# A change to a kernel

A Trainium2 kernel in Tile. Each change is traced through the code before it is run; then its result is given, and at the end why.

## The inputs

From the reference program:

~~~python
D_MODEL = 1024
BATCH = 1
SEQ = 128
DEPTH = 2
DEC_BATCH = 1
DEC_SEQ = 512
PAST_LEN = 128
GRID_W = 64
N_EVEN = (DEPTH + 1) // 2
N_ODD = DEPTH // 2
EPS = 1e-6
POOL_WIDTH = D_MODEL // 2
POOL_GROUPS = 4
POOL_GROUP_DIM = POOL_WIDTH // POOL_GROUPS
POOL_WINDOWS = (2, 4, 8, 16)
CONV_WIDTH = D_MODEL // 2
CONV_K = 3
EVEN_IN = POOL_WIDTH + 3 * CONV_WIDTH
EVEN_OUT = POOL_WIDTH + CONV_WIDTH
HEAD_DIM = 128
N_HEADS = D_MODEL // HEAD_DIM
N_KV_HEADS = N_HEADS // 4
QKV_WIDTH = (N_HEADS + 2 * N_KV_HEADS) * HEAD_DIM
Q_BLOCK = 128
ROPE_THETA = 10000.0
AXIS_DIM = HEAD_DIM // 2
D_FF = ((8 * D_MODEL // 3 + 255) // 256) * 256
kernel_name = "hybrid_pool_conv_gqa_diffusion_step"
_drawn_inputs = setup_inputs
def setup_inputs(seed: int = 0) -> dict:
    key = jax.random.key(seed)
    ks = jax.random.split(key, 24)
    nrm = lambda k, shape, s: jax.random.normal(k, shape, jnp.float32) * s
    return {
        "x_prompt": nrm(ks[0], (BATCH, SEQ, D_MODEL), 1.0),
        "x_sample": nrm(ks[1], (DEC_BATCH, DEC_SEQ, D_MODEL), 1.0),
        "cache_k": nrm(ks[2], (DEC_BATCH, N_ODD, PAST_LEN, N_KV_HEADS, HEAD_DIM), 1.0),
        "cache_v": nrm(ks[3], (DEC_BATCH, N_ODD, PAST_LEN, N_KV_HEADS, HEAD_DIM), 1.0),
        "c": nrm(ks[4], (DEC_BATCH, D_MODEL), 1.0),
        "c_ctx": nrm(ks[5], (D_MODEL,), 1.0),
        "w_ada": nrm(ks[6], (DEPTH, D_MODEL, 6 * D_MODEL), 0.5 * D_MODEL ** -0.5),
        "b_ada": nrm(ks[7], (DEPTH, 6 * D_MODEL), 0.02),
        "norm_g": 1.0 + nrm(ks[8], (DEPTH, 2, D_MODEL), 0.02),
        "w_in_even": nrm(ks[9], (N_EVEN, D_MODEL, EVEN_IN), D_MODEL ** -0.5),
        "pool_w": nrm(ks[10], (N_EVEN, POOL_GROUPS, POOL_GROUP_DIM, POOL_GROUP_DIM), POOL_GROUP_DIM ** -0.5),
        "pool_scale": 1.0 + nrm(ks[11], (N_EVEN, POOL_WIDTH), 0.02),
        "conv_w": nrm(ks[12], (N_EVEN, CONV_K, CONV_WIDTH), CONV_K ** -0.5),
        "conv_b": nrm(ks[13], (N_EVEN, CONV_WIDTH), 0.02),
        "w_out_even": nrm(ks[14], (N_EVEN, EVEN_OUT, D_MODEL), EVEN_OUT ** -0.5),
        "w_qkv": nrm(ks[15], (N_ODD, D_MODEL, QKV_WIDTH), D_MODEL ** -0.5),
        "q_gain": 1.0 + nrm(ks[16], (N_ODD, HEAD_DIM), 0.02),
        "k_gain": 1.0 + nrm(ks[17], (N_ODD, HEAD_DIM), 0.02),
        "w_o": nrm(ks[18], (N_ODD, N_HEADS * HEAD_DIM, D_MODEL), (N_HEADS * HEAD_DIM) ** -0.5),
        "w_ffn_in": nrm(ks[19], (DEPTH, D_MODEL, 2 * D_FF), D_MODEL ** -0.5),
        "w_ffn_out": nrm(ks[20], (DEPTH, D_FF, D_MODEL), D_FF ** -0.5),
        "final_g": 1.0 + nrm(ks[21], (D_MODEL,), 0.02),
    }
def setup_inputs(seed=0):
    import zlib
    import numpy as np
    out = dict(_drawn_inputs(seed))
    spreads = {}
    factors = {'cache_k': 8.0,
     'cache_v': 6.512,
     'pool_scale': 8.0,
     'conv_b': 8.0,
     'q_gain': 8.0,
     'k_gain': 8.189,
     'final_g': 7.473}
    for name, (base, spread) in spreads.items():
        noise = np.random.default_rng([zlib.crc32(name.encode()), seed]).standard_normal(out[name].shape)
        drawn = base * np.exp(spread * noise) if base else spread * noise
        out[name] = __import__('jax').numpy.asarray(drawn.astype(out[name].dtype))
    for name, factor in factors.items():
        out[name] = (out[name] * factor).astype(out[name].dtype)
    return out
~~~

## The kernel

This version passes the check below. Parts that the changes do not touch are left out, as marked.

~~~python
from contextlib import ExitStack
import numpy as np
import concourse.bass as bass
import concourse.tile as tile
from concourse import mybir
from concourse._compat import with_exitstack
F32 = mybir.dt.float32
F32R = mybir.dt.float32r
AF = mybir.ActivationFunctionType
ALU = mybir.AluOpType
AX = mybir.AxisListType
P = 128
D = 1024
KB = D // P
CTX = 128
LAT = 512
T = CTX + LAT
HT = T // 2
TX = T + 2
DFF = 2816
FB = DFF // P
HEADS = 8
KVH = 2
EPS = 1e-6
SM = P**-0.5
WC = 256
GROUPS = ((0, 8), (8, 16), (16, 22))
WINDOWS = (2, 4, 8, 16)
PAD = 8
UL = PAD + CTX + PAD + LAT + PAD
S_C = 0
S_NG = 16
S_PS = 48
S_CW = 52
S_CB = 64
S_QG = 68
S_KG = 69
S_FG = 70
S_BA = 78
NS = S_BA + 96
C_ID = 0
C_SEL = 128
C_EDGE = 130
NC = C_EDGE + 4 * 32
# ... lines 45 to 67 left out
):
    nc = tc.nc
    V, S, G, PE = nc.vector, nc.scalar, nc.gpsimd, nc.tensor
    pers = ctx.enter_context(tc.tile_pool(name="pers", bufs=1))
    wpool = ctx.enter_context(tc.tile_pool(name="wpool", bufs=2))
    tpool = ctx.enter_context(tc.tile_pool(name="tpool", bufs=8))
    psum = ctx.enter_context(tc.tile_pool(name="psum", bufs=3, space=bass.MemoryType.PSUM))
    ps_turn = [0, 3]
    def ps_tile(name, at=None):
        if at is None:
            at = ps_turn[0] % ps_turn[1]
            ps_turn[0] += 1
        return psum.tile([P, 2, 512], F32, tag=f"mm{at}", bufs=1, name=name)
    def ps_small(name):
        return psum.tile([P, 512], F32, tag="one", bufs=2, name=name)
    def tmp(name):
        return tpool.tile([P, UL], F32, tag="t", name=name)
    x = pers.tile([P, KB, T], F32, name="x")
    bufA = (pers.tile([P, KB, TX], F32R, name="ah"), pers.tile([P, KB, TX], F32R, name="al"))
    bufB = (pers.tile([P, KB, TX], F32R, name="bh"), pers.tile([P, KB, TX], F32R, name="bl"))
    sm = pers.tile([P, NS], F32, name="sm")
    kc = pers.tile([P, NC], F32, name="kc")
    ones = pers.tile([P, P], F32, name="ones")
    epst = pers.tile([P, 1], F32, name="epst")
    mod = [pers.tile([P, 48, 2], F32, name=f"mod{l}") for l in range(2)]
    sc = {(l, n): pers.tile([P, KB, 2], F32, name=f"sc{l}{n}") for l in range(2) for n in range(2)}
    rstd = pers.tile([P, T], F32, name="rstd")
    silc = pers.tile([P, KB, 2], F32, name="silc")
    shr = pers.tile([P, KB, 4], F32R, name="shr")
    ident = kc[:, C_ID : C_ID + P]
    def edge(g):
        return kc[:, C_EDGE + 32 * g : C_EDGE + 32 * g + 32].rearrange("p (s e c) -> p s e c", s=2, e=2)
    SEG = ((0, 0, CTX), (1, CTX, T))
    THREE = ((0, 0), (0, 1), (1, 0))
    def halves(ap):
        return ap.rearrange("p (a b) -> p a b", a=2)
    def flat(ps):
        return ps.rearrange("p a b -> p (a b)")
    def pmain(ps):
        return ps[:, :, 0:HT]
    def bias(ev, cond):
        return ev[:, T + cond : T + cond + 1]
    def pair(dst, src, how=lambda a: a, eng=V):
        h, l = how(dst[0]), how(dst[1])
        S.activation(h, src, AF.Copy)
        eng.tensor_tensor(out=l, in0=src, in1=h.bitcast(F32), op=ALU.subtract)
    class Pipe:
        def __init__(self):
            self.due, self.now = [], 0
        def later(self, n, fn):
            self.due.append((self.now + n, fn))
        def run_due(self):
            ready = [f for d, f in self.due if d <= self.now]
            self.due = [(d, f) for d, f in self.due if d > self.now]
            for f in ready:
                f()
        def step(self, mm=None, post=None):
            self.now += 1
            if mm:
                mm()
            self.run_due()
            if post:
                post()
    pipe = Pipe()
    class Stream:
        eng = V
        def __init__(self, jobs):
            self.jobs, self.raw, self.parts = jobs, {}, {}
            self.loaded = self.done = self.at = 0
        def load(self, upto, cut=False):
            while self.loaded < min(upto, len(self.jobs)):
                src, name, _ = self.jobs[self.loaded]
                raw = wpool.tile([P] + list(src.shape[1:]), F32, tag="raw", name=f"raw_{name}")
                for h in range(2 if cut else 1):
                    part = slice(P * h, P * h + P) if cut else slice(None)
                    nc.sync.dma_start(raw[:, :, part], src[:, :, part])
                self.raw[self.loaded] = raw
                self.loaded += 1
        def split(self, upto, ahead=True):
            while self.done <= min(upto, 2 * len(self.jobs) - 1):
                i, half = divmod(self.done, 2)
                self.load(i + 1)
                name, view = self.jobs[i][1:]
                src = view(self.raw[i], half)
                self.parts[self.done] = tuple(
                    wpool.tile([P] + list(src.shape[1:]), F32R, tag=t, bufs=3, name=f"{t}_{name}_{half}") for t in ("wh", "wl")
                )
                pair(self.parts[self.done], src, eng=self.eng)
                if half and ahead:
                    self.load(i + 3)
                self.done += 1
        def next(self):
            p = self.at
            self.at += 1
            self.split(self.at)
            return self.parts.pop(p)
    def block_mm(ps, w, rhs, kn, ext=False, mcol=0, k0=0, ks=None):
        cols = slice(mcol * P, mcol * P + P)
        span = ((0, 0, HT), (1, HT, TX if ext else T))
        for k in ks or range(kn):
            for a, b in THREE:
                for h, lo, hi in span:
# ... lines 170 to 175 left out
                    )
    def ada_pe(ch, acc, quarters):
        for q in quarters:
            raw = ada_raw.pop(0)
            for j in range(2):
                k = 2 * q + j
                PE.matmul(acc[0:2, :], silc[:, k, :], raw[:, j, :], start=k == 0, stop=k == KB - 1)
    def ada_row(ch, acc):
        row = tmp(f"row_{ch}")[0:2, 0:512]
        S.activation(row, acc[0:2, :], AF.Copy)
        return row
    def ada_turn(ch, row):
        ps = ps_small(f"adat_{ch}")
        for b in range(4):
            PE.matmul(
                ps[:, 2 * b : 2 * b + 2],
                row[:, b * P : b * P + P],
                kc[0:2, C_SEL : C_SEL + 2],
                start=True,
                stop=True,
            )
        ada_done(0, 4 * ch, ps[:, 0:8].rearrange("p (b c) -> p b c", c=2))
    class AdaDve:
        def __init__(self, jobs):
            self.todo = [(l, b0, n, b) for l, b0, n in jobs for b in range(n)]
            self.at, self.raw = 0, []
        def load(self):
            at = self.at + len(self.raw)
            if at < len(self.todo):
                raw = p1.tile([P, D], F32, tag="araw", bufs=6, name=f"rawa_{at}")
                nc.sync.dma_start(raw, wada[at])
                self.raw.append(raw)
        def run(self, rows, hold=True):
            for _ in range(rows):
# ... lines 210 to 216 left out
                if b == 0:
                    self.got = p1.tile([P, 8, 2, 2], F32, tag="got", bufs=2, name=f"got_{l}_{b0}")
# ... lines 219 to 237 left out
                self.load()
    def ada_done(l, b0, got):
        n = got.shape[1]
        V.tensor_tensor(
            out=mod[l][:, b0 : b0 + n, :],
            in0=got,
            in1=sm[:, S_BA + 48 * l + b0 : S_BA + 48 * l + b0 + n, None].broadcast_to((P, n, 2)),
            op=ALU.add,
        )
        part, k0 = divmod(b0, 8)
        if part in (1, 4):
            g0 = S_NG + 8 * (2 * l + part // 3) + k0
            V.scalar_tensor_tensor(
                out=sc[l, part // 3][:, k0 : k0 + n, :],
                in0=mod[l][:, b0 : b0 + n, :],
                scalar=1.0,
                in1=sm[:, g0 : g0 + n, None].broadcast_to((P, n, 2)),
                op0=ALU.add,
                op1=ALU.mult,
            )
        known.add((l, part, k0 + n))
    known = set()
    class Norm:
        def __init__(self, name):
            self.name = name
            self.acc = tmp(f"ssq_{name}")
            self.n = 0
        def add(self, k, eng=None, cols=slice(0, T), pool_only=False):
            if pool_only and k > 1:
                sq = self.sq
            else:
                sq = self.sq = tmp(f"sq_{self.name}_{k}") if k else self.acc
            if pool_only:
                G.tensor_tensor(out=sq[:, cols], in0=x[:, k, cols], in1=x[:, k, cols], op=ALU.mult)
            else:
                S.activation(sq[:, cols], x[:, k, cols], AF.Square)
            if k:
                (eng or G).tensor_tensor(out=self.acc[:, cols], in0=self.acc[:, cols], in1=sq[:, cols], op=ALU.add)
        def finish(self, hs=(0, 1), small=False):
            if small:
                for h in hs:
                    rsqrt_of(self.acc, rstd, self.name, 1, (h,), ps_small(f"ms_{self.name}_{h}"))
            else:
                rsqrt_of(self.acc, rstd, self.name, 1, hs)
    def log_exp_tables():
        tc.keep_in_program_order(S.preload_act_table_set("natural_log_exp_and_others"))
    def rsqrt_of(acc, out, name, f, hs=(0, 1), one=None):
        ps = ps_tile(f"ms_{name}_{hs[0]}") if one is None else one[:, None, :]
        a, b = hs[0] * HT, hs[-1] * HT + HT
        for i, h in enumerate(hs):
            PE.matmul(ps[:, i, 0:HT], ones, acc[:, h * HT : h * HT + HT], start=True, stop=True)
        ms = ps[:, 0 : len(hs), 0:HT]
        y = tmp(f"y_{name}_{hs[0]}")
        def cut(t):
            return t[:, a:b].rearrange("p (a b) -> p a b", a=len(hs))
        S.activation(cut(y), ms, AF.Ln, bias=epst, scale=float(f))
        S.activation(y[:, a:b], y[:, a:b], AF.Exp, scale=-0.5)
        S.activation(acc[:, a:b], y[:, a:b], AF.Square)
        V.scalar_tensor_tensor(out=cut(acc), in0=ms, scalar=EPS / f, in1=cut(acc), op0=ALU.add, op1=ALU.mult)
        V.tensor_scalar(acc[:, a:b], acc[:, a:b], -0.5 * f, 1.5, op0=ALU.mult, op1=ALU.add)
        V.tensor_tensor(out=out[:, a:b], in0=y[:, a:b], in1=acc[:, a:b], op=ALU.mult)
    def prep(k, dst, l, n):
        assert (l, 3 * n + 1, 4 if (l, 3 * n + 1, 4) in known and k < 4 else 8) in known
        h, lo = dst
        s = sc[l, n]
        for c, a, b in SEG:
            S.activation(h[:, k, a:b], x[:, k, a:b], AF.Identity, scale=s[:, k, c : c + 1])
        for c, a, b in SEG:
            V.scalar_tensor_tensor(
                out=lo[:, k, a:b],
                in0=x[:, k, a:b],
                scalar=s[:, k, c : c + 1],
                in1=h[:, k, a:b].bitcast(F32),
                op0=ALU.mult,
                op1=ALU.subtract,
            )
    def prep_shift(dst, l, n):
        assert (l, 3 * n, 8) in known
        h, lo = dst
        sh = mod[l][:, 24 * n : 24 * n + 8, :]
        V.tensor_copy(h[:, :, T:TX], sh)
        V.tensor_tensor(out=lo[:, :, T:TX], in0=sh, in1=h[:, :, T:TX].bitcast(F32), op=ALU.subtract)
    def residual(ps, m, l, gate0, hs=(0, 1)):
        assert (l, gate0 // 8, 8) in known
        g = mod[l]
        for c, h, a, b, lo in ((0, 0, 0, CTX, 0), (1, 0, CTX, HT, CTX), (1, 1, 0, HT, HT)):
            if h in hs:
                xs = x[:, m, lo : lo + b - a]
                V.scalar_tensor_tensor(
                    out=xs, in0=ps[:, h, a:b], scalar=g[:, gate0 + m, c : c + 1], in1=xs, op0=ALU.mult, op1=ALU.add
                )
    def scaled_main(ps, name):
        ev = tmp(name)
        V.tensor_tensor(out=halves(ev[:, 0:T]), in0=pmain(ps), in1=halves(rstd), op=ALU.mult)
        return ev
    def scaled(ps, name):
        ev = scaled_main(ps, name)
        S.activation(ev[:, T:TX], ps[:, 1, HT : HT + 2], AF.Copy)
        return ev
    def shifted(ev):
        for c, a, b in SEG:
            S.activation(ev[:, a:b], ev[:, a:b], AF.Identity, bias=bias(ev, c))
        return ev
    def by_cols(raw, half):
        n = raw.shape[2] // 2
        return raw[:, :, half * n : half * n + n]
    def w_jobs():
# ... lines 345 to 348 left out
        for l in range(2):
            if l:
                for t in range(6):
                    yield wqkv[t], f"qkv{t}", by_cols
                for t in range(4):
                    yield wo[t], f"wo{t}", by_cols
            for gi, (f0, f1) in enumerate(GROUPS):
                for t in range(f0, f1):
                    yield wfi[l, t], f"fi{l}_{t}", by_cols
                for t in range(4):
                    yield wfo[l, t, :, f0:f1, :], f"fo{l}_{gi}_{t}", by_cols
    ws = Stream(list(w_jobs()))
    def project(name, rhs, kn, n, done, ext=False, each=None, start=0):
        for i in range(start, n):
            ps = ps_tile(f"{name}_{i}")
            w = ws.next()
            if each:
                each(i)
            pipe.step(lambda: block_mm(ps, w, rhs, kn, ext=ext), lambda: done(i, ps))
    def updater(l, gate0, nrm, then):
        def done(k, ps):
            residual(ps, k, l, gate0)
            prep(k, *then)
            nrm.add(k)
            if k == KB - 1:
                prep_shift(*then)
                log_exp_tables()
                pipe.later(1, nrm.finish)
        return done
    def ffn(l, xin, hid, each=None, last=None):
        def part_a(j, psa):
            ea = scaled(psa, f"ea{l}_{j}")
            for c, a, b in SEG:
                S.activation(ea[:, a:b], ea[:, a:b], AF.Silu, bias=bias(ea, c))
            return ea
        def part_b(j, ea, psb):
            eb = scaled(psb, f"eb{l}_{j}")
            for c, a, b in SEG:
                V.scalar_tensor_tensor(
                    out=ea[:, a:b], in0=eb[:, a:b], scalar=bias(eb, c), in1=ea[:, a:b], op0=ALU.add, op1=ALU.mult
                )
            pair(hid, ea[:, 0:T], lambda t: t[:, j, 0:T])
        for gi, (f0, f1) in enumerate(GROUPS):
            held = {}
            def in_done(i, ps):
                j, b = divmod(i, 2)
                if b:
                    part_b(j, held.pop(j), ps)
                else:
                    held[j] = part_a(j, ps)
            project(f"fi{l}_{gi}", xin, KB, 2 * (f1 - f0), in_done, ext=True, each=each)
            if gi < len(GROUPS) - 1:
                project(f"fo{l}_{gi}", hid, f1 - f0, KB, lambda k, ps: residual(ps, k, l, 40), each=each)
            else:
                last(f1 - f0)
    nc.sync.dma_start(sm, small)
    with tc.tile_pool(name="pool1", bufs=1) as p1:
        silb = p1.tile([P, 2, D], F32, tag="silb", name="silb")
        junk = p1.tile([P, 512], F32, tag="junk", name="junk")
        ada_raw = []
        def ada_load(ch):
            for q in range(4):
                raw = p1.tile([P, 2, 512], F32, tag="araw", bufs=6, name=f"raw_ada{ch}_{q}")
                nc.sync.dma_start(raw, wada0[(ch + 1) // 2 if ch < 3 else 2, q])
                ada_raw.append(raw)
        startup = ExitStack()
        startup.enter_context(tc.manual_schedule())
        ada = AdaDve(
            [(0, 4, 4)] + [(0, 8 * p, 8) for p in (2, 4, 3, 5)] + [(1, 8 * p, 8) for p in (1, 0, 2, 4, 3, 5)]
        )
        ada_load(2)
        nc.sync.dma_start(kc, konst)
        nc.sync.dma_start(x[:, 0:4, :], xT[:, 0:4, :])
        ada_load(3)
        ws.load(1, cut=True)
        nc.sync.dma_start(x[:, 4:8, :], xT[:, 4:8, :])
        nc.sync.dma_start(silb, crows[None].broadcast_to((P, 2, D)))
        ada.load()
        ada.load()
        ada_load(0)
        ada.load()
        ada.load()
        ws.load(2, cut=True)
        ws.load(3)
        G.memset(ones, 1.0 / D)
        G.memset(epst, EPS)
        S.activation(silc, sm[:, S_C : S_C + 16].rearrange("p (k c) -> p k c", c=2), AF.Silu)
        nrm = Norm("a0")
        first = [ps_tile(f"pi_{m}") for m in range(3)]
        def first_mm(m, ks):
            block_mm(first[m], ws.parts[m], bufA, KB, ks=ks)
        acc = {ch: ps_small(f"adap_{ch}") for ch in (2, 3)}
        ada_pe(2, acc[2], range(4))
        row = ada_row(2, acc[2])
        ada_pe(3, acc[3], range(1))
        ada_turn(2, row)
        ada_pe(3, acc[3], range(1, 4))
        for k in range(4):
            nrm.add(k, pool_only=True)
        prep(0, bufA, 0, 0)
        prep(1, bufA, 0, 0)
        prep(2, bufA, 0, 0)
        ws.split(0, ahead=False)
        row = ada_row(3, acc[3])
        prep(3, bufA, 0, 0)
        ws.split(1, ahead=False)
        first_mm(0, range(0, 2))
        ada_turn(3, row)
# ... lines 457 to 460 left out
        S.activation(silb, silb, AF.Silu)
        for k in range(4, 8):
            nrm.add(k)
        first_mm(0, range(4, 8))
        first_mm(1, range(4, 8))
        ada.run(3, hold=False)
        ws.split(2, ahead=False)
        ada.run(1, hold=False)
        S.preload_act_table_set("natural_log_exp_and_others")
        acc = ps_small("adap_0")
        ada_pe(0, acc, range(4))
        row = ada_row(0, acc)
        nrm.finish((0,), small=True)
        first_mm(2, range(0, 1))
        ada_turn(0, row)
        first_mm(2, range(1, 3))
        prep_shift(bufA, 0, 0)
        for b, t in enumerate(bufA):
            V.tensor_copy(shr[:, :, 2 * b : 2 * b + 2], t[:, :, T:TX].bitcast(F32))
        nrm.finish((1,), small=True)
        fev = [scaled_main(first[m], f"ev_{m}") for m in range(1)]
        def first_bias(m):
            pb = ps_small(f"fbias_{m}")
            for k in range(KB):
                for i in range(2):
                    PE.matmul(
                        pb[0:4, 0:P],
                        shr[:, k, :],
                        ws.parts[m][i][:, k, :],
                        start=k == 0 and i == 0,
                        stop=k == KB - 1 and i == 1,
                    )
            row = tmp(f"frow_{m}")[0:4, 0:P]
            S.activation(row, pb[0:4, 0:P], AF.Copy)
            return row
        def first_turn(m, row):
            pb = ps_small(f"fturn_{m}")
            PE.matmul(pb[:, 0:2], row, kc[0:4, C_SEL : C_SEL + 2], start=True, stop=True)
            S.activation(fev[m][:, T:TX], pb[:, 0:2], AF.Copy)
        first_mm(2, range(3, 5))
        row = first_bias(0)
        ws.split(3, ahead=False)
        fev.append(scaled_main(first[1], "ev_1"))
        first_mm(2, range(5, 8))
        fev.append(scaled_main(first[2], "ev_2"))
        first_turn(0, row)
        row = first_bias(1)
        ws.split(4, ahead=False)
        rows = [row, first_bias(2)]
        for m in (1, 2):
            first_turn(m, rows[m - 1])
        startup.close()
        pwr = tmp("pwr")[:, 0:512].rearrange("p (g c) -> p g c", g=4)
        nc.sync.dma_start(pwr, pw)
        pwp = tuple(t[:, KB - 1, 0:512].rearrange("p (g c) -> p g c", g=4) for t in bufB)
        pair(pwp, pwr)
        def seqs(pad):
            return ((0, pad, CTX), (1, 2 * pad + CTX, LAT))
        def ends(t, a, n, w):
            full = t[:, a : a + n]
            d = [list(v) for v in full.ap]
            return bass.AP(
                tensor=full.tensor,
                offset=full.offset,
                ap=[d[0], [d[-1][0] * (n - w), 2], [d[-1][0], w]],
            )
        def pool_branch(g, ev):
            up = tmp(f"up_{g}")
            for z in (0, PAD + CTX, 2 * PAD + T):
                G.memset(up[:, z : z + PAD], 0.0)
            for c, o, n in seqs(PAD):
                a = c * CTX
                S.activation(up[:, o : o + n], ev[:, a : a + n], AF.Identity, bias=bias(ev, c))
            w, cur, lo, hi = 1, up, 0, UL
            while w < WINDOWS[g]:
                nxt = tmp(f"s_{g}_{w}")
                q = w // 2
                lo, hi = (lo + 1, hi) if w == 1 else (lo + q, hi - q)
                back, on = (1, 0) if w == 1 else (q, q)
                G.tensor_tensor(
                    out=nxt[:, lo:hi], in0=cur[:, lo - back : hi - back], in1=cur[:, lo + on : hi + on], op=ALU.add
                )
                w, cur = 2 * w, nxt
            pipe.later(2, lambda: pool_mid(g, up, cur))
        def pool_mid(g, up, cur):
            pl = tmp(f"pl_{g}")
            for c, o, n in seqs(PAD):
                e = ends(cur, o, n, PAD)
                V.tensor_tensor(out=e, in0=e, in1=edge(g)[:, c], op=ALU.mult)
                V.scalar_tensor_tensor(
                    out=pl[:, c * CTX : c * CTX + n],
                    in0=cur[:, o : o + n],
                    scalar=1.0 / WINDOWS[g],
                    in1=up[:, o : o + n],
                    op0=ALU.mult,
                    op1=ALU.subtract,
                )
            plp = tuple(p1.tile([P, T], F32R, tag=f"ac{t}", name=f"pl{t}_{g}") for t in "hl")
            pair(plp, pl[:, 0:T])
            pipe.later(3, lambda: pool_end(g, plp))
        def pool_end(g, plp):
            py = ps_tile(f"py_{g}")
            for a, b in THREE:
                for h in range(2):
                    PE.matmul(
                        py[:, h, 0:HT],
                        pwp[a][:, g, :],
                        plp[b][:, h * HT : h * HT + HT],
                        start=a == b,
                        stop=a == 1,
                    )
            s = sm[:, S_PS + g : S_PS + g + 1]
            S.activation(halves(bufB[0][:, g, 0:T]), pmain(py), AF.Identity, scale=s)
            V.scalar_tensor_tensor(
                out=halves(bufB[1][:, g, 0:T]),
                in0=pmain(py),
                scalar=s,
                in1=halves(bufB[0][:, g, 0:T].bitcast(F32)),
                op0=ALU.mult,
                op1=ALU.subtract,
            )
        ZL = T + 3
        def conv_sum(j, evc, evv):
            z = tmp(f"z_{j}")
            for o in (0, CTX + 1, ZL - 1):
                G.memset(z[:, o : o + 1], 0.0)
            if j < 3:
                shifted(evc)
            for c, o, n in seqs(1):
                a = c * CTX
                if j < 3:
                    G.tensor_tensor(
                        out=z[:, o : o + n], in0=evc[:, a : a + n], in1=evv[:, a : a + n], op=ALU.mult
                    )
                else:
# ... lines 596 to 604 left out
            def cw(i):
                return sm[:, S_CW + 4 * i + j : S_CW + 4 * i + j + 1]
# ... lines 607 to 668 left out
        def last0(kn):
            project("fo0_2", bufB, kn, KB, updater(0, 40, Norm("b0"), (bufA, 1, 0)), each=lambda i: ada.run(1))
        ffn(0, bufA, bufB, each=lambda i: ada.run(1), last=last0)
        assert ada.at == len(ada.todo)
    with tc.tile_pool(name="pool2", bufs=1) as p2:
        def pair_tile(shape, name):
            return tuple(p2.tile(shape, F32R, tag=name + t, name=name + t) for t in "hl")
        ropes = p2.tile([P, 2, LAT], F32, tag="rope", name="ropes")
        nc.sync.dma_start(ropes, rope)
        cosT, sinT = ropes[:, 0, :], ropes[:, 1, :]
        kt = pair_tile([P, KVH, P + LAT], "kt")
        kx = pair_tile([P, KVH, CTX], "kx")
        vt = pair_tile([P, KVH, 6 * P], "vt")
        rq = p2.tile([P, HEADS, 2, 5], F32, tag="rq", name="rq")
        for dst, srcd, nm in ((kt, ckT, "ck"), (vt, cv, "cv")):
            raw = tmp(f"raw_{nm}")
            rv = raw[:, 0 : KVH * P].rearrange("p (h c) -> p h c", h=KVH)
            nc.sync.dma_start(rv, srcd)
            pair(dst, rv, lambda a: a[:, :, 0:P])
        def swap(ev, name):
            rs = tmp(f"rs_{name}")
            q = P // 4
            for i, j in ((0, 1), (1, 0), (2, 3), (3, 2)):
                nc.sync.dma_start(rs[q * i : q * i + q, 0:LAT], ev[q * j : q * j + q, CTX:T])
            return rs
        def turned(ev, rs):
            V.tensor_tensor(out=rs[:, 0:LAT], in0=rs[:, 0:LAT], in1=sinT, op=ALU.mult)
            G.tensor_tensor(out=ev[:, CTX:T], in0=ev[:, CTX:T], in1=cosT, op=ALU.mult)
            V.tensor_tensor(out=ev[:, CTX:T], in0=ev[:, CTX:T], in1=rs[:, 0:LAT], op=ALU.add)
        held_k = []
        def k_head(i, ps):
            ev = shifted(scaled(ps, f"k_{i}"))
            sq = tmp(f"ksq_{i}")
            S.activation(sq[:, 0:T], ev[:, 0:T], AF.Square)
            held_k.append(lambda: k_mid(i, ev, sq))
        def k_mid(i, ev, sq):
            for h in range(2):
                rsqrt_of(sq, sq, f"k{i}", KB, (h,), ps_small(f"ms_k{i}_{h}"))
            V.scalar_tensor_tensor(
                out=ev[:, 0:T],
                in0=ev[:, 0:T],
                scalar=sm[:, S_KG : S_KG + 1],
                in1=sq[:, 0:T],
                op0=ALU.mult,
                op1=ALU.mult,
            )
            rs = swap(ev, f"k{i}")
            pipe.later(1, lambda: k_end(i, ev, rs))
        def k_end(i, ev, rs):
            turned(ev, rs)
            nc.sync.dma_start(nkT[:, i, :], ev[:, 0:CTX])
            pair(kx, ev[:, 0:CTX], lambda a: a[:, i, :])
            pair(kt, ev[:, CTX:T], lambda a: a[:, i, P : P + LAT])
        def v_end(j, ev):
            pt = ps_tile(f"vt_{j}")
            for b in range(5):
                PE.transpose(flat(pt)[:, b * P : b * P + P], ev[:, b * P : b * P + P], ident)
            pair(vt, flat(pt)[:, P : 5 * P], lambda a: a[:, j, P : 5 * P])
            pair(vt, flat(pt)[:, 0:P], lambda a: a[:, j, 5 * P : 6 * P])
        def q_head(h, ps):
            ev = scaled(ps, f"q_{h}")
            sq = tmp(f"qsq_{h}")
            gain = sm[:, S_QG : S_QG + 1]
            S.activation(ev[:, TX : TX + 2], ps[:, 1, HT : HT + 2], AF.Identity, scale=gain)
            def rest():
                for c, a, b in SEG:
                    S.activation(sq[:, a:b], ev[:, a:b], AF.Square, bias=bias(ev, c))
                for c, a, b in SEG:
                    S.activation(ev[:, a:b], ev[:, a:b], AF.Identity, scale=gain, bias=bias(ev, c + 2))
                rs = swap(ev, f"q{h}")
                pipe.later(1, lambda: q_mid(h, sq))
                pipe.later(2 if h > 2 else 1, lambda: q_end(h, ev, rs))
            if h > 2:
                pipe.later(0, rest)
            else:
                rest()
        def q_end(h, ev, rs):
            turned(ev, rs)
            pair(bufB, ev[:, 0:T], lambda t: t[:, h, 0:T])
        def q_mid(h, sq):
            pm = ps_small(f"qms_{h}")
            for b in range(5):
                PE.matmul(pm[:, b : b + 1], sq[:, b * P : b * P + P], ones[:, 0:1], start=True, stop=True)
            y, t = sq[:, 0:5], sq[:, 8:13]
            S.activation(y, pm[:, 0:5], AF.Ln, bias=epst, scale=float(KB))
            S.activation(y, y, AF.Exp, scale=-0.5)
            V.tensor_tensor(out=t, in0=y, in1=y, op=ALU.mult)
            V.scalar_tensor_tensor(out=t, in0=pm[:, 0:5], scalar=EPS / KB, in1=t, op0=ALU.add, op1=ALU.mult)
            V.tensor_scalar(t, t, -0.5 * KB, 1.5, op0=ALU.mult, op1=ALU.add)
            for i, f in enumerate((SM, -SM)):
                V.scalar_tensor_tensor(out=rq[:, h, i, :], in0=y, scalar=f, in1=t, op0=ALU.mult, op1=ALU.mult)
        def qkv_done(i, ps):
            if i < 2:
                k_head(i, ps)
            elif i < 4:
                ev = shifted(scaled(ps, f"v_{i - 2}"))
                nc.sync.dma_start(nvT[:, i - 2, :], ev[:, 0:CTX])
                pipe.later(1, lambda: v_end(i - 2, ev))
                held_k.pop(0)()
            else:
                q_head(i - 4, ps)
        project("pq", bufA, KB, 7, qkv_done, ext=True)
        def column(n, name):
            return p2.tile([P, 4], F32, tag="st", bufs=8, name=name)[:, 0:n]
        def pt_tile(name):
            return tuple(p2.tile([P, 5, 2 * P], F32R, tag=f"pt{t}", name=name + t) for t in "hl")
        def normalise(u, pe, su):
            if u % 2:
                V.tensor_scalar(pe, pe, su, None, op0=ALU.mult)
            else:
                S.activation(pe, pe, AF.Copy, scale=su)
        class CtxUnit:
            def __init__(self, kv):
                self.kv, self.nm, self.hs = kv, f"c{kv}", slice(4 * kv, 4 * kv + 4)
            def scores(self):
                self.ps = ps_small(f"sc_{self.nm}").rearrange("p (h s) -> p h s", h=4)
                for hh in range(4):
                    for n, (a, b) in enumerate(THREE):
                        PE.matmul(
                            self.ps[:, hh, :],
                            bufB[a][:, 4 * self.kv + hh, 0:CTX],
                            kx[b][:, self.kv, :],
                            start=n == 0,
                            stop=n == 2,
                        )
            def peak(self):
                mx = self.mx = column(4, f"mx_{self.nm}")
                V.tensor_reduce(out=mx, in_=self.ps, axis=AX.X, op=ALU.max)
                V.tensor_tensor(out=mx, in0=mx, in1=rq[:, self.hs, 1, 0], op=ALU.mult)
            def exps(self):
                self.pe = tmp(f"pe_{self.nm}")[:, 0:512].rearrange("p (h s) -> p h s", h=4)
                mx, self.su = self.mx, column(4, f"su_{self.nm}")
                for b in range(4):
                    S.activation(
                        self.pe[:, b, :],
                        self.ps[:, b, :],
                        AF.Exp,
                        bias=mx[:, b : b + 1],
                        scale=rq[:, 4 * self.kv + b, 0, 0:1],
                        accum_out=self.su[:, b : b + 1],
                    )
            def weights(self):
                V.reciprocal(self.su, self.su)
                V.tensor_tensor(
                    out=self.pe, in0=self.pe, in1=self.su[:, :, None].broadcast_to((P, 4, P)), op=ALU.mult
                )
            def turn(self):
                pt = ps_small(f"t_{self.nm}")
                for hh in range(4):
                    PE.transpose(pt[:, hh * P : hh * P + P], self.pe[:, hh, :], ident)
                self.turned = pt
            def keep(self):
                self.pt = pt_tile(f"pt_{self.nm}")
                pair(self.pt, self.turned, lambda a: flat(a)[:, 0:512])
            def values(self):
                po = ps_small(f"o_{self.nm}")
                for n, (a, b) in enumerate(THREE):
                    PE.matmul(
                        po, vt[a][:, self.kv, 5 * P : 6 * P], flat(self.pt[b])[:, 0:512], start=n == 0, stop=n == 2
                    )
                self.po = po
            def store(self):
                pair(bufB, self.po.rearrange("p (h s) -> p h s", h=4), lambda a: a[:, self.hs, 0:CTX])
        class LatUnit:
            pts = {}
            def __init__(self, h, qb):
                self.h, self.qb, self.kv, self.nm = h, qb, h // 4, f"{h}_{qb}"
                self.key = h, qb // 2
                if not qb % 2:
                    self.values = None
            def scores(self):
                self.ps = ps_tile(f"s_{self.nm}", 0)
                q0 = CTX + self.qb * P
                for n, (a, b) in enumerate(THREE):
                    for hf in range(2):
                        PE.matmul(
                            self.ps[:, hf, 0:HT],
                            bufB[a][:, self.h, q0 : q0 + P],
                            kt[b][:, self.kv, hf * HT : hf * HT + HT],
                            start=n == 0,
                            stop=n == 2,
                        )
            def peak(self):
                mx = self.mx = column(1, f"mx_{self.nm}")
                V.tensor_reduce(out=mx, in_=pmain(self.ps), axis=AX.XY, op=ALU.max)
                V.tensor_scalar(mx, mx, rq[:, self.h, 1, self.qb + 1 : self.qb + 2], None, op0=ALU.mult)
# ... lines 855 to 866 left out
            def weights(self):
                V.reciprocal(self.su, self.su)
                normalise(self.qb, self.pe, self.su)
            def turn(self):
                pt = self.turned = ps_tile(f"t_{self.nm}", 1)
                for s in range(5):
                    PE.transpose(flat(pt)[:, s * P : s * P + P], self.pe[:, s * P : s * P + P], ident)
            def keep(self):
                i = self.qb % 2
                if not i:
                    self.pts[self.key] = pt_tile(f"pt_{self.nm}")
                pair(
                    self.pts[self.key],
                    flat(self.turned)[:, 0:T].rearrange("p (s q) -> p s q", s=5),
                    lambda a: a[:, :, i * P : i * P + P],
                )
            def values(self):
                got = self.pts.pop(self.key)
                po = ps_small(f"o_{self.nm}")
                for s in range(5):
                    for n, (a, b) in enumerate(THREE):
                        PE.matmul(
                            po[:, 0 : 2 * P],
                            vt[a][:, self.kv, s * P : s * P + P],
                            got[b][:, s, :],
                            start=s == 0 and n == 0,
                            stop=s == 4 and n == 2,
                        )
                self.po = po
            def store(self):
                c0 = CTX + (self.qb - 1) * P
                pair(bufB, self.po[:, 0 : 2 * P], lambda t: t[:, self.h, c0 : c0 + 2 * P])
        units = []
        for kv in range(KVH):
# ... lines 901 to 904 left out
        def pieces(name, rhs, kn, todo, cuts, ext, done, share=1, k0=0):
            box = {}
            def piece(i, c):
                if c == 0:
                    if i % share == 0:
                        box["w"] = ws.next()
                    box["ps"] = ps_tile(f"{name}_{i}", 2)
                n = kn // cuts
                block_mm(box["ps"], box["w"], rhs, kn, ext, i % share, k0, range(c * n, c * n + n))
                if c == cuts - 1:
                    ps = box["ps"]
                    return lambda: done(i, ps)
            return [lambda i=i, c=c: piece(i, c) for i in todo for c in range(cuts)]
        fills = pieces("pq", bufA, KB, range(7, 12), KB, True, qkv_done)
        fills += pieces("wa", bufB, 4, range(KB), 4, False, lambda m, ps: residual(ps, m, 1, 16), share=2)
        W_UNIT, W_VALUES, W_PIECE = 10, 12, 6
        work = len(units) * W_UNIT + len(units) // 2 * W_VALUES + len(fills) * W_PIECE
        spent, posts, ws.eng = 0, [], G
        with tc.manual_schedule():
            for u, unit in enumerate(units):
                pipe.now += 1
                for f in posts:
                    f()
                posts = []
                unit.scores()
                last = units[u - 2] if u > 1 and units[u - 2].values else None
                if last:
                    last.values()
                if u:
                    units[u - 1].turn()
                unit.peak()
# ... lines 936 to 938 left out
                unit.weights()
                spent += W_UNIT + (W_VALUES if last else 0)
                while fills and not posts and spent + W_PIECE / 2 <= work * (u + 1) / len(units):
                    posts = [f for f in (fills.pop(0)(),) if f]
                    spent += W_PIECE
# ... lines 944 to 952 left out
        def turn(unit):
            unit.turn()
            unit.keep()
        def finish(unit):
            unit.values()
            unit.store()
        pipe.later(1, lambda: turn(units[-1]))
        pipe.later(2, lambda: finish(units[-1]))
        wpart = [ws.next()]
        fw = [ps_tile(f"wb_{m}") for m in range(2)]
        for m in range(2):
            pipe.step(lambda: block_mm(fw[m], wpart[0], bufB, 4, mcol=m, k0=4, ks=range(3)))
        assert not pipe.due
        out_done = updater(1, 16, Norm("b1"), (bufA, 1, 1))
        for m in range(2):
            pipe.step(lambda: block_mm(fw[m], wpart[0], bufB, 4, mcol=m, k0=4, ks=(3,)), lambda: out_done(m, fw[m]))
        for m in range(2, KB):
            if not m % 2:
                wpart[0] = ws.next()
            ps = ps_tile(f"wb_{m}")
            pipe.step(
                lambda: block_mm(ps, wpart[0], bufB, 4, mcol=m % 2, k0=4), lambda: out_done(m, ps)
            )
    def last1(kn):
        nrm = Norm("fin")
        def gain(k, cols=slice(0, T)):
            S.activation(x[:, k, cols], x[:, k, cols], AF.Copy, scale=sm[:, S_FG + k : S_FG + k + 1])
        def whole(k, ps):
            residual(ps, k, 1, 40)
            nrm.add(k)
            gain(k)
        def out(cols):
            for k in range(KB):
                xs = x[:, k, cols]
                (G if k % 4 == 3 else V).tensor_tensor(out=xs, in0=xs, in1=rstd[:, cols], op=ALU.mult)
                if k % 4 == 3:
                    nc.sync.dma_start(yT[:, k - 3 : k + 1, cols], x[:, k - 3 : k + 1, cols])
        project("fo1_2", bufB, kn, KB - 2, whole)
        log_exp_tables()
        w = [ws.next(), ws.next()]
        ps = [ps_tile(f"fo1_2_{m}") for m in (KB - 2, KB - 1)]
        for h in range(2):
            cols = slice(h * HT, h * HT + HT)
            for m in range(2):
                for k in range(kn):
                    for a, b in THREE:
                        PE.matmul(
                            ps[m][:, h, 0:HT],
                            w[m][a][:, k, :],
                            bufB[b][:, k, cols],
                            start=k == 0 and a == b,
                            stop=k == kn - 1 and a == 1,
                        )
                residual(ps[m], KB - 2 + m, 1, 40, (h,))
                nrm.add(KB - 2 + m, V, cols)
            nrm.finish((h,))
            for m in range(2):
                gain(KB - 2 + m, cols)
        for h in range(2):
            out(slice(h * HT, h * HT + HT))
    ffn(1, bufA, bufB, last=last1)
def _constants():
    k = np.zeros((P, NC), np.float32)
    k[:, C_ID : C_ID + P] = np.eye(P)
    k[0:4, C_SEL : C_SEL + 2] = [[1, 0], [0, 1], [1, 0], [0, 1]]
    for g, w in enumerate(WINDOWS):
        for s, n in enumerate((CTX, LAT)):
            at = np.r_[0:PAD, n - PAD : n]
            cnt = np.clip(at + w // 2, 0, n) - np.clip(at - w // 2, 0, n)
            c0 = C_EDGE + 32 * g + 16 * s
            k[:, c0 : c0 + 16] = (np.float32(w) / cnt.astype(np.float32))[None]
    return k
def _rope():
    inv = (10000.0 ** (-np.arange(0, P // 2, 2) / (P // 2))).astype(np.float32)
    t = np.arange(LAT)
    row, col = (t // 64).astype(np.float32), (t % 64).astype(np.float32)
    ang = np.concatenate([inv[:, None] * row] * 2 + [inv[:, None] * col] * 2, 0).astype(np.float64)
    sign = np.repeat([-1.0, 1.0, -1.0, 1.0], P // 4)[:, None]
    return np.ascontiguousarray(np.stack([np.cos(ang), sign * np.sin(ang)], 1).astype(np.float32))
def _rows(v):
    return np.asarray(v).reshape(-1, P).T
def _tiles(w, cols=WC):
    k, n = w.shape[0] // P, w.shape[1] // cols
    return np.ascontiguousarray(w.reshape(k, P, n, cols).transpose(2, 1, 0, 3))
def _blocks(w, order):
    return w.reshape(len(w), -1, P)[:, list(order)].reshape(len(w), -1)
_IN_ORDER = [0, 1, 2, 3] + [b + j for j in range(4) for b in (8, 12, 4)]
_FFN_ORDER = [b + j for j in range(FB) for b in (0, FB)]
_ADA_ORDER = [4, 5, 6, 7]
_ADA_ORDER += [8 * p + b for p in (2, 4, 3, 5, 7, 6, 8, 10, 9, 11) for b in range(8)]
_SHAPES = (
    ("yT", (P, KB, T)),
    ("nkT", (P, KVH, CTX)),
    ("nvT", (P, KVH, CTX)),
)
def kernel(**inputs):
# ... lines 1049 to 1053 left out
    small = np.concatenate(
        [
            _rows(v)
            for v in (
                cc,
                i["norm_g"],
# ... lines 1060 to 1091 left out
    args = [nc.dram_tensor(k, v.shape, mybir.dt.from_np(v.dtype), kind="ExternalInput").ap() for k, v in arrays.items()]
    args += [nc.dram_tensor(k, s, F32, kind="ExternalOutput").ap() for k, s in _SHAPES]
# ... lines 1094 to 1098 left out
    return tuple(np.ascontiguousarray(v) for v in (y[None, :CTX], y[None, CTX:], nk, nv))
~~~

## The check

Each version is built for the chip and then run in the instruction-level simulator with its race detector on. The run must end, and the outputs must be finite and agree with the reference within bounds. A version can fail by a data race, a semaphore race, a deadlock, NaN or inf, wrong values, a read of memory that it has not written, or a refusal by the build. The simulator fills memory that was never written with NaN and refuses most reads of bytes that still belong to an earlier tile. Tile gives a tile its slot at its first write; tiles of one tag take their slots in the order in which the code first writes them, while other ready work may be reordered; a deadlock over slots is found when the kernel is built.

## Change 1, to the kernel above

~~~diff
--- before.py
+++ after.py
@@ -429,6 +429,8 @@
         ada.load()
         ada.load()
         ws.load(2, cut=True)
+        pwr = tmp("pwr")[:, 0:512].rearrange("p (g c) -> p g c", g=4)
+        nc.sync.dma_start(pwr, pw)
         ws.load(3)
         G.memset(ones, 1.0 / D)
         G.memset(epst, EPS)
@@ -503,6 +505,8 @@
         fev.append(scaled_main(first[1], "ev_1"))
         first_mm(2, range(5, 8))
         fev.append(scaled_main(first[2], "ev_2"))
+        pwp = tuple(t[:, KB - 1, 0:512].rearrange("p (g c) -> p g c", g=4) for t in bufB)
+        pair(pwp, pwr)
         first_turn(0, row)
         row = first_bias(1)
         ws.split(4, ahead=False)
@@ -510,10 +514,6 @@
         for m in (1, 2):
             first_turn(m, rows[m - 1])
         startup.close()
-        pwr = tmp("pwr")[:, 0:512].rearrange("p (g c) -> p g c", g=4)
-        nc.sync.dma_start(pwr, pw)
-        pwp = tuple(t[:, KB - 1, 0:512].rearrange("p (g c) -> p g c", g=4) for t in bufB)
-        pair(pwp, pwr)
         def seqs(pad):
             return ((0, pad, CTX), (1, 2 * pad + CTX, LAT))
         def ends(t, a, n, w):
@@ -555,7 +555,7 @@
                     op0=ALU.mult,
                     op1=ALU.subtract,
                 )
-            plp = tuple(p1.tile([P, T], F32R, tag=f"ac{t}", name=f"pl{t}_{g}") for t in "hl")
+            plp = tuple(t[:, 5 + g % 2, 0:T] for t in bufB)
             pair(plp, pl[:, 0:T])
             pipe.later(3, lambda: pool_end(g, plp))
         def pool_end(g, plp):
@@ -920,7 +920,7 @@
         W_UNIT, W_VALUES, W_PIECE = 10, 12, 6
         work = len(units) * W_UNIT + len(units) // 2 * W_VALUES + len(fills) * W_PIECE
         spent, posts, ws.eng = 0, [], G
-        with tc.manual_schedule():
+        with ExitStack():
             for u, unit in enumerate(units):
                 pipe.now += 1
                 for f in posts:
~~~

### Trace

1. Hunks, in order.
- Startup: `pwr = tmp("pwr")` (tag `t`, 8 slots) and its DMA move between `ws.load(2, cut=True)` and `ws.load(3)`.
- After `ev_2`: `pwp` (bufB block 7, columns 0:512) and `pair(pwp, pwr)` arrive.
- After `startup.close()`: those four lines go.
- `pool_mid`: `plp` changes from pool1 tiles, tags `ach`/`acl`, to `t[:, 5 + g % 2, 0:T]` of bufB.
- Attention: `tc.manual_schedule()` becomes `ExitStack()`.

2. Does the earlier `pwr` exhaust tag `t`? Printed startup writers are `row_2`, `ssq_a0`, `sq_a0_1`, `row_3`, four `sq` tiles, `row_0`, two `y` tiles, `ev_0..2` and three `frow` tiles. In the passing code `ssq_a0` outlives the eight tiles after it, so slots come from whatever is free and not by strict rotation. Near the end the live set is `pwr`, `ev_0`, `ev_1`, `ev_2` and one `frow`, which is five. Earlier it is `pwr`, `ssq_a0` and passing squares or rows. Eight slots suffice.

3. Who writes `pwr` before the pair? `nc.sync.dma_start(pwr, pw)` fills all 512 columns, and the pair reads the same view. Tile derives the DMA wait. `pwp` has 4 x 128 columns in block 7, within TX = 642. Startup uses bufA, not bufB, in the printed lines. ACT writes F32R and VectorE subtracts from SBUF operands. Removing the later block removes no explicit wait. This closes.

4. Shapes of the new `plp`: block 5 or 6, columns 0:640, F32R. The matmul takes `h * HT : h * HT + HT`, so 0:320 and 320:640. Operands are legal, and pool1 only shrinks.

5. Which blocks alternate? g = 0 gives 5, g = 1 gives 6, g = 2 gives 5, g = 3 gives 6. The old tiles were separate allocations per g, so a later `pair` waited for release of the earlier tile. Now bytes are shared within one tile, and program order alone decides which value a read means.

6. Is `pool_end(g)` issued before `pool_mid(g + 2)`? `pool_branch` at count b queues `pipe.later(2, ...)` for the middle, which queues `pipe.later(3, ...)` for the end. Middle is at b+2, end at b+5. With branches at consecutive counts 0, 1, 2, 3, middles fall at 2, 3, 4, 5 and ends at 5, 6, 7, 8. Then `pool_mid(2)` at 4 rewrites block 5 before `pool_end(0)` reads it at 5. Groups 0 and 2 need branches about three counts apart.

7. What spacing is used? The calls lie in `mixer_in`, which is left out. Branches 0 to 2 all at count 0 and branch 3 at 1 would hold three `up` and three `cur` tiles plus group 3's own, which exceeds eight slots, so some spacing exists. Spacing of one count fits the slots and also fits the old tiles, whose release merely delayed a pair.

8. Would wide spacing save it? EVEN_OUT has eight blocks; pool takes 0..3 through `bufB[0][:, g, 0:T]`, which leaves 4..7 for conv j, so block 5 is presumably conv 1 and block 6 conv 2. `_IN_ORDER` completes conv 1's triple at i = 9 and conv 2's at i = 12. Starting at i = 3 as count 1, these are counts 7 and 10. Branch spacing of three puts `pool_end(2)` near count 11, after conv 1's earliest write, so block 5 would collide. A middle pattern such as 0, 1, 3, 4 ends at 5, 6, 8, 9 and could fit if the conv write is delayed slightly. `conv_gate` is left out, so that delay cannot be read.

9. Does removing the manual schedule in attention break slots? `mm0`, `mm1`, `mm2` and `one` are first written in code order per tag, and the code order was itself feasible when enforced. The earliest unfinished instruction therefore can always advance. Data waits are still generated by Tile, including PSUM bank ordering. The omitted lines 936-938 and 944-952 cannot be checked.

10. Would overwriting be flagged as a race? Tile would order the accesses in program order, so the matmul would read finite but wrong pooled data.

11. Weighing: the startup move and the schedule change appear sound. The risk is blocks 5 and 6: too little spacing loses group 0 or 1's data, too much meets conv's blocks. Only a narrow hidden pattern avoids both. The forecast is wrong values, with real doubt because the calls are not printed.

Verdict before the run: it gives wrong values (chance of passing: 40 in 100).

### Result

The version deadlocked.

~~~text
DeadlockException: Deadlock detected!
Tile raw_ada0_1_122 (needed by I-123, InstDMACopy from kernel.py::412) is waiting for a slot of tag 'araw' of pool 'pool1' (bufs=6); all of that tag's slots are held by raw_ada0_0_120, raw_ada3_1_105, raw_ada3_2_107, raw_ada3_3_109, rawa_0_116, rawa_1_118.
If the tiles on a line above must be live at the same time, raise bufs= for their tag or give some of them another tag.
  line 1094, in kernel: with tile.TileContext(nc) as tc:
~~~

## Trying a fix

The message names tag `araw` of `pool1`, six slots. `raw_ada0_1` is its twelfth tile: four of `ada_load(2)`, four of `ada_load(3)`, `rawa_0`, `rawa_1`, `raw_ada0_0`. It needs `raw_ada3_1` released by `ada_pe(3, acc[3], range(1, 4))`, which follows `ada_turn(2, row)` on TensorE and so needs `row_2`. `row_2` has tag `t`. Change 1 puts the first write of `pwr`, of the same tag, ahead of it in code, yet its DMA stands behind `ada_load(0)` in the fixed order of the manual schedule. So `raw_ada0_1` waits for `row_2`, `row_2` for `pwr`, and `pwr` for `raw_ada0_1`. Eight slots of `t` do not help; the order closes the ring. A repair must issue the `pwr` DMA before the sync queue depends on `row_2`. Just before `ada_load(0)` does so, keeps the early load and takes no extra space.

~~~diff
--- before.py
+++ after.py
@@ -426,10 +426,10 @@
         ada.load()
         ada.load()
+        pwr = tmp("pwr")[:, 0:512].rearrange("p (g c) -> p g c", g=4)
+        nc.sync.dma_start(pwr, pw)
         ada_load(0)
         ada.load()
         ada.load()
         ws.load(2, cut=True)
-        pwr = tmp("pwr")[:, 0:512].rearrange("p (g c) -> p g c", g=4)
-        nc.sync.dma_start(pwr, pw)
         ws.load(3)
         G.memset(ones, 1.0 / D)
~~~

Ahead of `pwr` on the sync queue, `rawa_0` and `rawa_1` need only four releases, all by `ada_pe(2, acc[2], range(4))`, which needs no tile of tag `t`. `row_2` can then follow and release the `araw` tiles of channel 3. Near the end of startup five `t` tiles are live of eight, so space holds. Two risks were hidden by the deadlock: `plp` in blocks 5 and 6, whose timing rests on left-out calls, and the freed order in attention. Chance of passing: 52 in 100.

The patched version gave wrong values.

~~~text
output 0 (1, 128, 1024): relative error 8.361e-01 (under 2e-2 is asked for); farthest at (0, 76, 763): -37.58738327026367 for 29.343725204467773
output 1 (1, 512, 1024): relative error 9.257e-01 (under 2e-2 is asked for); farthest at (0, 72, 651): 49.080833435058594 for -13.820526123046875
output 2 (1, 1, 128, 2, 128): relative error 7.791e-01 (under 2e-2 is asked for); farthest at (0, 0, 14, 1, 10): -22.237838745117188 for 8.623126029968262
output 3 (1, 1, 128, 2, 128): relative error 7.767e-01 (under 2e-2 is asked for); farthest at (0, 0, 24, 1, 109): -2.0009829998016357 for 1.8460417985916138
~~~

### A second try, on top of the first

The first fault is gone: the build finished, and values it had hidden are now wrong. Outputs 2 and 3 are `nkT` and `nvT`, made in `k_head`, `k_mid`, `k_end` and `qkv_done` before any attention unit, so the fault lies in layer 0 and not in `ExitStack()`. `pair(pwp, pwr)` still has its data and block 7 as before. What remains is `plp` in blocks 5 and 6 of `bufB`, as steps 6 and 8 feared. A middle comes 2 steps after its branch, an end 3 steps later. Branches less than three steps apart let group 2 overwrite block 5 before `pool_end(0)` reads it; wider spacing likely meets the conv outputs, whose lines are left out. Both orders are program order, so no race shows. `plp` can take a tile of its own per group, which the `pool1` tags `ach` and `acl` give under either spacing.

~~~diff
--- before.py
+++ after.py
@@ -556,5 +556,5 @@
                     op1=ALU.subtract,
                 )
-            plp = tuple(t[:, 5 + g % 2, 0:T] for t in bufB)
+            plp = tuple(p1.tile([P, T], F32R, tag=f"ac{t}", name=f"pl{t}_{g}") for t in "hl")
             pair(plp, pl[:, 0:T])
             pipe.later(3, lambda: pool_end(g, plp))
~~~

Each group again has its own tile, and a later one of the tag waits for the matmuls of `pool_end`, so neither another group nor a conv output can replace the operands. The space is what the passing kernel used, since `pwr` stays in `tpool`. The early `pwr`, the early pair and the free attention schedule remain; all three already built without deadlock or race report. The main doubt is a changed schedule once `ach` and `acl` hold slots again. Chance of passing: 87 in 100.

The patched version passed the check.

The pass confirms that wrong values went with `plp` in `bufB`, and the two patches together cure both faults for the check; the patched version was not run on a chip. That hunk is given up; the early `pwr` and `ExitStack()` stay, neither tested alone. "less than three steps apart" holds for groups 0 and 2, not for neighbours: two steps put `pool_mid(2)` at 6, after `pool_end(0)` at 5. Spacing and the conv writes were guessed from left-out lines. The "must" of the first try is too strict: a tag of its own for `pwr`, or its old place after `startup.close()`, would open the ring as well.

## Why change 1 failed

The deciding rule, from the stated behaviour of Tile, is that tiles of one tag are first written in code order, even while slots are free. Under `manual_schedule` a queue also keeps its own order, and the two orders together can close a ring. Before the change `pwr` was first written after `startup.close()`, behind all startup rows.

The second fault follows another rule. Tile protects a value in a reused slot by making the next tile in that slot wait for the last use of the old one. Slices of one lasting tile such as `bufB` get no such renewal: a write in between, in program order, replaces the value, and a later read, such as that of `pool_end(g)`, gets the new one with no race to report. The tags `ach` and `acl` in `pool1` had kept each `plp` whole until its matmuls were done. Which write did the harm is not decided by the printed lines: another group's or a conv output's may have replaced a `plp`, or a `plp` may have replaced a conv output already stored in block 5 or 6.

On a chip. The build stops while the instructions are being ordered, so no program exists and nothing reaches a chip.

The trace in hindsight. Step 2 went wrong. It counted live tiles of tag `t` and ended "Eight slots suffice", which is true but does not decide the case. It did not ask what stands ahead of the `pwr` DMA on `nc.sync`, though `ada_load(0)`, `bufs=6` for `araw` and the order of `ada_turn(2, row)` are all printed.

Step 3 closed with the DMA wait and never asked what waits for `pwr`. Step 11 then called the startup move sound.

Steps 5 to 8 looked at the right place for the second fault. The forecast of wrong values missed the first result, because the build stopped first, but the run after the first patch gave wrong values, and the patched version passed once `plp` had its own tiles again. The spacing that they could not read stays unknown. Step 9's doubt about attention did not come true in the patched version.

To carry over. When a DMA into a tile of a shared tag is moved earlier under a manual schedule, list the tiles of that tag written later in the code and check whether any load ahead of the DMA on its queue needs one of them to get its slot. Counting free slots of the tag does not answer this. When a tile of a tag is replaced by a slice of a lasting tile, check every other write to those bytes up to the last read, and also whether the slice overwrites a value that is still to be read, since no slot wait protects either.
